# A change to a kernel

A Trainium2 kernel in Tile. Each change is traced through the code before it is run; then its result is given, and at the end why.

## The inputs

From the reference program:

~~~python
D_MODEL = 1024
BATCH = 1
SEQ = 256
DEPTH = 2
HEAD_DIM = 64
ATTN_Q_HEADS = 8
ATTN_KV_HEADS = 2
ATTN_GROUP = ATTN_Q_HEADS // ATTN_KV_HEADS
WINDOW = 128
ATTN_BLOCK = 128
ROPE_THETA = 10000.0
ATTN_WIDTH = ATTN_Q_HEADS * HEAD_DIM
KV_WIDTH = ATTN_KV_HEADS * HEAD_DIM
CONV_WIDTH = D_MODEL // 2
SHORT_CONV_K = 3
HY_SPLITS = (ATTN_WIDTH, KV_WIDTH, KV_WIDTH, CONV_WIDTH, CONV_WIDTH, CONV_WIDTH)
HY_IN_WIDTH = sum(HY_SPLITS)
HY_OUT_WIDTH = ATTN_WIDTH + CONV_WIDTH
GLA_HEADS = 4
GLA_KEY_DIM = D_MODEL // 2
GLA_VAL_DIM = D_MODEL
GLA_DK = GLA_KEY_DIM // GLA_HEADS
GLA_DV = GLA_VAL_DIM // GLA_HEADS
GLA_GATE_RANK = 16
GLA_GATE_NORMALIZER = 16.0
GLA_CHUNK = 64
GLA_SPLITS = (GLA_KEY_DIM, GLA_KEY_DIM, GLA_VAL_DIM, GLA_GATE_RANK, GLA_VAL_DIM)
GLA_IN_WIDTH = sum(GLA_SPLITS)
D_FF = 2816
FFN_CONV_K = 3
PLE_DIM = 256
MAX_POS_OFFSET = 1024
N_EVEN = (DEPTH + 1) // 2
N_ODD = DEPTH // 2
RMS_EPS = 1e-6
DEPTH_2 = 1
EPS = 1e-6
ROPE_THETA_2 = 500000.0
def setup_inputs(seed=0):
    out = dict(first_inputs(seed))
    for name, value in second_inputs(seed + 1).items():
        if name != "x":
            out[name + "_2"] = value
    return out
def setup_inputs(seed=0):
    import zlib
    import numpy as np
    out = dict(_drawn_inputs(seed))
    spreads = {}
    factors = {'ple_norm': 3.802,
     'hy_q_norm': 5.43,
     'hy_k_norm': 5.438,
     'hy_sinks': 4.496,
     'gla_gate_bias': 2.855,
     'norm_mix_g_2': 4.108,
     'da_lambda_2': 6.858,
     'da_subln_g_2': 8.0,
     'gate_bias_2': 8.0,
     'norm_mem_g_2': 8.0,
     'mem_kv_norm_g_2': 8.0,
     'norm_ffn_g_2': 28.064,
     'final_norm_g_2': 8.063}
    for name, (base, spread) in spreads.items():
        noise = np.random.default_rng([zlib.crc32(name.encode()), seed]).standard_normal(out[name].shape)
        drawn = base * np.exp(spread * noise) if base else spread * noise
        out[name] = __import__('jax').numpy.asarray(drawn.astype(out[name].dtype))
    for name, factor in factors.items():
        out[name] = (out[name] * factor).astype(out[name].dtype)
    return out
~~~

## The kernel

This version passes the check below. Parts that the changes do not touch are left out, as marked.

~~~python
import numpy as np
from contextlib import ExitStack
import concourse.bass as bass
from concourse import mybir
F32 = mybir.dt.float32
F32R = mybir.dt.float32r
BF16 = mybir.dt.bfloat16
I32 = mybir.dt.int32
U32 = mybir.dt.uint32
AF = mybir.ActivationFunctionType
OP = mybir.AluOpType
AX = mybir.AxisListType
PSUM = bass.MemoryType.PSUM
T = 256
AHEAD = 2
D = 1024
KD = 8
# ... lines 18 to 31 left out
    return np.take(w, order, axis=axis)
# ... lines 33 to 70 left out
def _pack_weights(inp):
# ... lines 72 to 83 left out
    def block(key):
# ... lines 85 to 152 left out
NSMALL = _n
# ... lines 154 to 181 left out
def _constants():
# ... lines 183 to 188 left out
    p1 = np.zeros((128, 128))
    p2 = np.zeros((128, 128))
# ... lines 191 to 204 left out
    c["wmask"] = np.concatenate([np.where(k > q, 0.0, NEG), np.where(k <= q, 0.0, NEG)], axis=1)
    gm = []
    for half in (32, 16, 8, 4, 2, 1):
        b = 2 * half
        gm.append((i[:, None] // b == i[None, :] // b) & (i[:, None] % b < half) & (i[None, :] % b >= half))
    gm.append(np.eye(128) > 0)
    c["gla"] = np.concatenate([g * 1.0 for g in gm], axis=1)
    a = np.concatenate([c[n] for n, _ in _CONST], axis=1).astype(np.float32)
    b = np.concatenate([c[n] for n, _ in _CONST2], axis=1).astype(np.float32)
    return np.ascontiguousarray(a), np.ascontiguousarray(b)
def _pack(inp):
# ... lines 216 to 222 left out
    return {
        "wts": _pack_weights(inp),
        "pu": np.ascontiguousarray(f["peer_u_2"][0]),
        "pv": np.ascontiguousarray(f["peer_v_2"][0]),
        "small": _pack_small(inp),
# ... lines 228 to 231 left out
        "p": np.concatenate([fm(f["p"][0, 0]), fm(f["p"][1, 0])], axis=1),
        "pos": np.concatenate([f["positions"], f["positions_2"]], axis=0),
        "glr": np.ascontiguousarray(glr.reshape(8, 128, 16).transpose(1, 0, 2).reshape(128, 128)),
        "gup": np.ascontiguousarray(f["gla_w_gate_up"][0]),
        "ggb": np.ascontiguousarray(f["gla_gate_bias"]),
        "ixw": np.ascontiguousarray(w2[:, 2880:2888].reshape(8, 128, 8).transpose(1, 0, 2).reshape(128, 64)),
        "lam": np.ascontiguousarray(f["da_lambda_2"].reshape(1, 256)),
        "keys": np.ascontiguousarray(keys.transpose(1, 3, 0, 2).reshape(128, 1024)),
    }
class _Kernel:
# ... lines 242 to 248 stand in the diff
        self.uid += 1
        return f"{s}_{self.uid}"
    def weight_pools(self, stack, raw_bufs, hl_bufs, side="left"):
        raw = stack.enter_context(self.tc.tile_pool(name=self.name("wraw"), bufs=raw_bufs, side=side))
        hl = stack.enter_context(self.tc.tile_pool(name=self.name("whl"), bufs=hl_bufs, side=side))
        self.wraw = self.wraw + [raw] * raw_bufs
# ... lines 255 to 261 stand in the diff
        nc = self.nc
        for i in range(len(self.parted), min(self.wi + n, len(self.plan))):
            if len(self.raw) == i:
                self.fetch()
            pool = self.whl[i % len(self.whl)]
# ... lines 267 to 273 stand in the diff
        i = self.wi
        assert self.plan[i] == key, (self.plan[i], key)
        self.ahead(1)
        self.wi += 1
        return self.parted[i]
    def start(self, gen):
        if next(gen, self) is not self:
            self.tasks.append(gen)
    def tick(self):
        for g in list(self.tasks):
            if next(g, self) is self:
                self.tasks.remove(g)
    def drain(self):
        while self.tasks:
            self.tick()
    def act(self, out, in_, func, **kw):
        nc, tc = self.nc, self.tc
        group = _SETS[func]
        nosync = mybir.DependencyInfo(mybir.DependencyClass.NoSync, mybir.DependencyReason.DATA)
        if group != self.act_set:
            ld = nc.scalar.add_instruction(
                mybir.InstLoadActFuncSet(name=nc.get_next_instruction_name(), act_func_set_id=group, ins=[], outs=[]))
            for name in self.act_users:
                tc.add_manual_dep(ld.ins, name, nosync, reason="tables in use")
            self.act_set, self.act_load, self.act_users = group, ld, []
        r = nc.scalar.activation(out, in_, func, **kw)
        tc.add_manual_dep(r.ins, self.act_load.ins.name, nosync, reason="tables loaded")
        self.act_users.append(r.ins.name)
        return r
    def mm3(self, ps, wh, wl, xh, xl, first, last):
        mm = self.nc.tensor.matmul
        mm(ps, lhsT=wh, rhs=xh, start=first, stop=False, skip_group_check=True)
        mm(ps, lhsT=wh, rhs=xl, start=False, stop=False, skip_group_check=True)
        mm(ps, lhsT=wl, rhs=xh, start=False, stop=last, skip_group_check=True)
    def mmps(self, shape=(128, 256), tag="mm"):
        return self.psum_mm.tile(list(shape), F32, tag=tag, name=self.name("mm"))
    def accps(self, shape=(128, 2, 256)):
        return self.psum_acc.tile(list(shape), F32, tag="acc", name=self.name("acc"))
    def nblock(self, xh, xl, *key):
        wh, wl = self.wblock(*key)
        ps = self.mmps()
# ... lines 315 to 323 left out
        ps = [self.mmps() for _ in range(n)]
# ... lines 325 to 349 left out
    def sm(self, key, j=0, w=1):
# ... lines 351 to 363 left out
        self.act(out, ps, AF.Ln, scale=1.0 / n, bias=self.eps[: out.shape[0]])
        self.act(out, out, AF.Exp, scale=-0.5)
    def bcast_rstd(self, pool, ssq, ones, n, tag="rstd", out=None):
        ps = self.psum_sm.tile([128, T], F32, tag="sm", name=self.name("st"))
        self.nc.tensor.matmul(ps, lhsT=ones, rhs=ssq, start=True, stop=True)
        r = pool.tile([128, T], F32, tag=tag, name=self.name("rs")) if out is None else out
# ... lines 370 to 372 left out
        ps = self.accps((128, 2))
        for tt in range(2):
            self.nc.tensor.matmul(ps[:, tt : tt + 1], lhsT=ssq[:, tt * 128 : tt * 128 + 128],
                                  rhs=self.ones[:, 0:1], start=True, stop=True)
        r = pool.tile([128, 2], F32, tag="rcol", name=self.name("rc"))
        self.rstd(r, ps[:, 0:2], D)
        return r
    def prep_tile(self, x, n, gain, ssq, xh, xl, eng=None):
# ... lines 381 to 386 left out
        return [pool.tile([128, KD, T], F32R, tag=t, name=self.name(t)) for t in ("xh", "xl")]
    def begin_norm(self, which=None):
        if which is not None:
            self.cur = which
        self.nrm = self.sets[self.cur]
        self.ssq = self.nrm.tile([128, T], F32, tag="ssq", name=self.name("ssq"))
        self.rs = self.nrm.tile([128, T], F32, tag="rstd", name=self.name("rs"))
        self.xh, self.xl = self.parts(self.nrm)
    def end_norm(self):
        self.due = self.nrm, self.ssq, self.rs
    def finish_norm(self):
        if self.due:
            pool, ssq, rs = self.due
# ... lines 400 to 412 left out
        nc.vector.tensor_scalar(ang, r, self.sm(freq), None, op0=OP.mult)
# ... lines 414 to 426 left out
        ps = self.accps((128, T))
        nc.tensor.matmul(ps, lhsT=perm, rhs=x, start=True, stop=True)
# ... lines 429 to 433 left out
    def softmax(self, pool, ps, nh, K, scale, sink=None, normalise=True):
# ... lines 435 to 437 left out
        nc.vector.tensor_reduce(mx, ps, axis=AX.X, op=OP.max)
# ... lines 439 to 447 left out
        for h in range(nh):
            self.act(e[:, h], ps[:, h], AF.Exp, bias=mx[:, h : h + 1], scale=scale,
                                 accum_out=sm_[:, h : h + 1])
# ... lines 451 to 460 left out
        ps = self.accps((128, 4, 128))
# ... lines 462 to 467 left out
    def pair_attention(self, p1, pool, q, k, v, masks, oh, ol, scale, sinks=None):
# ... lines 469 to 471 left out
        def scores(b):
            tt, g, js = banks[b]
            n, K, rows = len(js), 128 * (tt + 1), slice(64 * g, 64 * g + 64)
# ... lines 475 to 484 left out
        def turn(b):
            tt, g, js = banks[b]
            blocks = [e[b][:, i, kt * 128 : kt * 128 + 128] for i in range(len(js)) for kt in range(tt + 1)]
            pT[b] = self.transpose_bank(p1, blocks, f"pT{b}")
        def values(j):
            po = self.accps((128, T))
            for g in range(2):
                rows = slice(64 * g, 64 * g + 64)
                nc.tensor.matmul(po[rows, 0:128], lhsT=v[:, 0, rows], rhs=pT[g][:, j],
                                 start=True, stop=True, skip_group_check=True)
                p = pT[2 + 2 * (j // 2) + g]
                for kt in range(2):
                    nc.tensor.matmul(po[rows, 128:256], lhsT=v[:, kt, rows], rhs=p[:, 2 * (j % 2) + kt],
                                     start=kt == 0, stop=kt == 1, skip_group_check=True)
            self.split(oh[:, j], ol[:, j], po)
# ... lines 500 to 510 left out
    def run(self):
        nc, tc, ctx = self.nc, self.tc, self.ctx
        A = self.A
        cp = ctx.enter_context(tc.tile_pool(name="const", bufs=1))
# ... lines 515 to 524 left out
        self.last = cp.tile([128, 16], F32, name="lastg")
# ... lines 526 to 528 left out
        self.ident, self.ones, self.iota = c1[:, 0:128], c1[:, 128:256], c1[:, 256:384]
        with ExitStack() as s1:
            c2p = s1.enter_context(tc.tile_pool(name="const2", bufs=1))
            self.sets = [set_a, s1.enter_context(tc.tile_pool(name="nrmb", bufs=1))]
            self.small = c2p.tile([128, NSMALL], F32, name="small")
# ... lines 534 to 580 left out
    def done(self, s):
# ... lines 582 to 585 left out
    def hy_stage(self):
        nc, tc = self.nc, self.tc
        with tc.tile_pool(name="hy1", bufs=1) as p1, tc.tile_pool(name="hy2", bufs=2) as p2, \
                tc.tile_pool(name="hy4", bufs=4) as p4:
# ... lines 590 to 643 left out
            acc = self.acc4()
# ... lines 645 to 668 left out
    def ffn_stage(self, l, next_gain):
        nc, tc = self.nc, self.tc
        with tc.tile_pool(name="ff1", bufs=1) as p1, tc.tile_pool(name="ff2", bufs=4) as p2:
# ... lines 672 to 674 left out
            acc = None
# ... lines 676 to 714 left out
        with tc.tile_pool(name="pl2", bufs=3) as p2:
# ... lines 716 to 726 left out
    def gla_stage(self):
        nc, tc = self.nc, self.tc
        with tc.tile_pool(name="gl1", bufs=1) as p1:
# ... lines 730 to 734 left out
            with tc.tile_pool(name="gl0", bufs=1) as p0, tc.tile_pool(name="gl02", bufs=2) as p02:
# ... lines 736 to 747 left out
            with tc.tile_pool(name="gl3", bufs=1) as p3, tc.tile_pool(name="gl2", bufs=2) as p2:
# ... lines 749 to 780 left out
        xh, xl, rs = self.xh, self.xl, self.rs
# ... lines 782 to 790 left out
        ps = self.accps((128, T))
# ... lines 792 to 798 left out
        for tt in range(2):
# ... lines 800 to 821 left out
        mm(ps, lhsT=xh, rhs=wh, start=first, stop=False, skip_group_check=True)
        mm(ps, lhsT=xh, rhs=wl, start=False, stop=False, skip_group_check=True)
        mm(ps, lhsT=xl, rhs=wh, start=False, stop=last, skip_group_check=True)
# ... lines 825 to 831 left out
        self.act(e, e, AF.Exp, scale=-1.0)
    def gla_scores(self, p1, p2, g, q, k, v, so, oh, ol):
# ... lines 834 to 837 left out
        def prepare(level, half):
            gv = g.rearrange("p h (n a b) -> p (h n) a b", a=2, b=half)
            d = p2.tile([128, 4, T], F32, tag="gd", name=self.name("gd"))
            dv = d.rearrange("p h (n a b) -> p (h n) a b", a=2, b=half)
            ref = gv[:, :, 0, half - 1 : half].broadcast_to([128, gv.shape[1], half])
            nc.vector.tensor_tensor(dv[:, :, 0], ref, gv[:, :, 0], op=OP.subtract)
            nc.vector.tensor_tensor(dv[:, :, 1], gv[:, :, 1], ref, op=OP.subtract)
            self.act(d, d, AF.Exp)
            ops[level] = decayed(d, d)
# ... lines 847 to 881 left out
        for tt in range(2):
# ... lines 883 to 889 left out
        for c in range(3):
            rows = slice(64 * (c % 2), 64 * (c % 2) + 64)
# ... lines 892 to 940 left out
    def mix_stage(self):
        nc, tc = self.nc, self.tc
        with tc.tile_pool(name="mx1", bufs=1) as p1, tc.tile_pool(name="mx2", bufs=2) as p2:
            xh, xl, rs = self.xh, self.xl, self.rs
# ... lines 945 to 977 left out
            rcol = self.col_rstd(p1, self.ssq)
# ... lines 979 to 1009 left out
            pv = [self.mmps((128, 512)) for _ in range(2)]
# ... lines 1011 to 1024 left out
            gate = [p1.tile([128, 8, T], F32, name="gatea"), self.pp]
# ... lines 1026 to 1033 left out
            acc = None
            pend = []
            for m in range(4):
# ... lines 1037 to 1056 left out
                for _ in range(2 if m else 0):
                    n, mh, ml = pend.pop(0)
                    if acc is None:
                        acc = self.acc4()
# ... lines 1061 to 1064 left out
    def indexer(self, p1, p2, qi, ki, iw, amask):
# ... lines 1066 to 1071 left out
        def bank(tt, jj, g):
            K = 128 * (tt + 1)
            t, rows = slice(tt * 128, tt * 128 + 128), slice(64 * g, 64 * g + 64)
# ... lines 1075 to 1083 left out
        def best(tt, rounds):
# ... lines 1085 to 1088 left out
            if rounds[-1] == 7:
                nc.vector.tensor_scalar(amask[tt], sc[tt], -2.0e38, NEG, op0=OP.is_gt, op1=OP.mult)
                own = amask[tt][:, 128 * tt :]
# ... lines 1092 to 1098 left out
    def diff_attention(self, p1, pool, q, k, v, nlam, g08, oh, ol):
# ... lines 1100 to 1102 left out
        def scores(b):
            tt, heads, m = banks[b]
            n, K, rows = len(heads), 128 * (tt + 1), slice(64 * m, 64 * m + 64)
# ... lines 1106 to 1120 left out
        room = p1.tile([128, 8, 128], F32, tag="qi", name="aTroom")
        def turn(b):
            tt, heads, _ = banks[b]
            blocks = [e[b][0][:, i, kt * 128 : kt * 128 + 128] for i in range(len(heads)) for kt in range(tt + 1)]
            aT[b] = self.transpose_bank(p1, blocks, "aT4", None if b == 4 else room[:, 2 * b : 2 * b + 4])
        def values(h):
            ps = self.accps((128, T))
            c = slice(h * 128, h * 128 + 128)
            nc.tensor.matmul(ps[:, 0:128], lhsT=v[:, 0, c], rhs=aT[0][:, h], start=True, stop=True,
                             skip_group_check=True)
            p = aT[2 + 2 * (h // 2)]
            for kt in range(2):
                nc.tensor.matmul(ps[:, 128:256], lhsT=v[:, kt, c], rhs=p[:, 2 * (h % 2) + kt], start=kt == 0,
                                 stop=kt == 1, skip_group_check=True)
            o = pool.tile([128, T], F32, tag="ru", name=self.name("dao"))
            nc.scalar.copy(o, ps)
            sq = pool.tile([128, T], F32, tag="rw", name=self.name("dasq"))
            nc.scalar.activation(sq, ps, AF.Square)
            return h, o, sq
# ... lines 1140 to 1167 left out
    def mem_stage(self):
        nc, tc = self.nc, self.tc
        with tc.tile_pool(name="me1", bufs=1) as p1, tc.tile_pool(name="me2", bufs=2) as p2:
            xh, xl, rs = self.xh, self.xl, self.rs
# ... lines 1172 to 1185 left out
            def attend():
                for t in range(6):
                    if t < 4:
# ... lines 1189 to 1194 left out
                        e[hp, tt], _ = self.softmax(p2, ps, 2, 256, 128.0 ** -0.5)
# ... lines 1196 to 1200 left out
                    yield
            self.start(attend())
            pv = [self.mmps((128, 512)) for _ in range(2)]
            for i in range(4):
                wh, wl = self.wblock("memv", i)
                for kk in range(2):
                    c = slice(kk * 512, kk * 512 + 512)
                    k8 = 2 * i + kk
                    for tt in range(2):
                        t = slice(tt * 128, tt * 128 + 128)
                        self.mm3x(pv[tt], mh[:, k8, t], ml[:, k8, t], wh[:, c], wl[:, c], k8 == 0, k8 == 7)
                self.tick()
            for tt in range(2):
                nc.scalar.activation(v[:, tt], pv[tt], AF.Copy, scale=mcol[:, tt : tt + 1])
# ... lines 1215 to 1217 left out
            for h in range(4):
                po = self.mmps()
                for tt in range(2):
                    for kt in range(2):
                        nc.tensor.matmul(po[:, tt * 128 : tt * 128 + 128], lhsT=v[:, kt, h * 128 : h * 128 + 128],
                                         rhs=PT[h // 2, tt][:, 2 * (h % 2) + kt], start=kt == 0, stop=kt == 1,
                                         skip_group_check=True)
                self.split(oh[:, h], ol[:, h], po)
            acc = self.acc4()
            for kk in range(4):
                self.kblock(acc, oh[:, kk], ol[:, kk], kk == 0, kk == 3, "memo", kk)
            self.residual(acc, self.last[:, 0:8])
    def peer_stage(self):
# ... lines 1231 to 1238 stand in the diff
            rs = self.rs
            q = p1.tile([128, KD, T], F32, tag="q", name="peerq")
# ... lines 1241 to 1361 stand in the diff
        io = po.tile([128, 128], F32, tag="junk", bufs=1, name="io")
        v.tensor_tensor(io, self.ident, self.iota, op=OP.mult)
        cols = pw.tile([128, 4], F32, name="cols")
        ip, low, high = cols[:, 0:1], cols[:, 1:2], cols[:, 2:3]
        v.tensor_reduce(ip, io, axis=AX.X, op=OP.add)
        v.tensor_reduce(low, self.ident.rearrange("p (c h r) -> p c h r", c=4, h=2)[:, :, 0], axis=AX.XY, op=OP.add)
        v.tensor_scalar(high, low, -1.0, 1.0, op0=OP.mult, op1=OP.add)
        strips = [pw.tile([128, 4, 63], F32, name=f"strip{i}") for i in range(3)]
        for t in strips:
            nc.gpsimd.memset(t, 0.0)
        rs5 = self.rs.rearrange("p (t c h r) -> p t h c r", t=2, c=4, h=2)
        gate5 = slot[:, 1].rearrange("p (t c h r) -> p t h c r", t=2, c=4, h=2)
# ... lines 1374 to 1397 stand in the diff
                for c in range(4):
                    k = 32 * c + 16 * h + r
                    keep(nc.tensor.matmul(ps[:, c], lhsT=idb[:, k : k + 1].broadcast_to([128, 128]),
# ... lines 1401 to 1407 stand in the diff
            for h in range(2):
# ... lines 1409 to 1416 stand in the diff
                    junk = po.tile([128, 128], F32, tag="junk", bufs=1, name=self.name("junk"))
                    v.scalar_tensor_tensor(junk, self.iota, slot[:, 0, t : t + 1], bank[h][:, c], op0=OP.is_equal,
                                           op1=OP.mult, accum_out=a[:, h, c : c + 1])
            v.tensor_tensor(a, a, rs5[:, tt, :, :, r], op=OP.mult)
            self.act(a, a, AF.Gelu)
            w = w5[:, tt, :, :, r]
            v.tensor_tensor(w, a, gate5[:, tt, :, :, r], op=OP.mult)
# ... lines 1424 to 1516 stand in the diff
        hs = slice(h * 16, h * 16 + 16)
        pairs = [(c, tt) for c in range(2) for tt in range(2)]
        keys = p2.tile([128, 128], F32, tag="keys", bufs=1, name=self.name("keys"))
        nc.scalar.dma_start(keys, self.A["keys"][:, h * 128 : h * 128 + 128])
        ps = [self.accps((128, 2, 128)) for _ in range(2)]
        for c, tt in pairs:
            rows = slice(64 * c, 64 * c + 64)
            nc.tensor.matmul(ps[c][:, tt], lhsT=q[rows, tt * 128 : tt * 128 + 128], rhs=keys[rows], start=True, stop=True)
        if left:
            left()
        sc = self.x[:, 0:2].rearrange("p c (t k) -> p c t k", t=2)
        for c in range(2):
            nc.scalar.copy(sc[:, c], ps[c])
        st = p2.tile([128, 2, 2, 16], F32, tag="rst", bufs=1, name=self.name("rst"))
        it = p2.tile([128, 2, 2, 16], U32, tag="rit", bufs=1, name=self.name("rit"))
        itf = p2.tile([128, 2, 2, 16], F32, tag="ritf", bufs=1, name=self.name("ritf"))
        for c, tt in pairs:
            v.max(st[:, c, tt, 0:8], sc[:, c, tt])
        yield
        for c, tt in pairs:
            v.max_index(it[:, c, tt, 0:8], st[:, c, tt, 0:8], sc[:, c, tt])
        for c, tt in pairs[:2]:
            v.match_replace(sc[:, c, tt], st[:, c, tt, 0:8], sc[:, c, tt], -3.0e38)
        yield
        for c, tt in pairs[2:]:
            v.match_replace(sc[:, c, tt], st[:, c, tt, 0:8], sc[:, c, tt], -3.0e38)
        for c, tt in pairs:
            v.max(st[:, c, tt, 8:16], sc[:, c, tt])
        cand = self.x[:, 2:4]
        for tt in range(2):
            nc.gpsimd.tensor_tensor(cand[:, tt].rearrange("p (a b) -> p a b", a=16),
                                    st[:, 0, tt].unsqueeze(2).broadcast_to([128, 16, 16]),
                                    st[:, 1, tt].unsqueeze(1).broadcast_to([128, 16, 16]), op=OP.add)
        yield
        for c, tt in pairs:
# ... lines 1552 to 1556 left out
        for tt in range(2):
            v.max(best[tt][:, 0:8], cand[:, tt])
        for tt in range(2):
            v.max_index(pos[:, tt, 0:8], best[tt][:, 0:8], cand[:, tt])
        yield
        for tt in range(2):
            v.match_replace(cand[:, tt], best[tt][:, 0:8], cand[:, tt], -3.0e38)
        for tt in range(2):
            v.max(best[tt][:, 8:16], cand[:, tt])
        yield
        for tt in range(2):
            v.max_index(pos[:, tt, 8:16], best[tt][:, 8:16], cand[:, tt])
        pij = p2.tile([128, 2, 2, 16], U32, tag="pij", bufs=1, name=self.name("pij"))
# ... lines 1570 to 1573 left out
        yield
        io = self.iota[:, 0:16].unsqueeze(1).broadcast_to([128, 16, 16])
        eq = self.x[:, 0:4].rearrange("p n (a b) -> p n a b", a=16)
        for n, (c, tt) in enumerate(pairs):
            v.tensor_tensor(eq[:, n], pf[:, c, tt].unsqueeze(2).broadcast_to([128, 16, 16]), io, op=OP.is_equal)
            nc.gpsimd.tensor_tensor(eq[:, n], eq[:, n], itf[:, c, tt].unsqueeze(1).broadcast_to([128, 16, 16]),
                                    op=OP.mult)
        yield
        def last():
            for n, (c, tt) in enumerate(pairs):
                v.tensor_reduce(tok[:, tt, c, hs], eq[:, n], axis=AX.X, op=OP.add)
        return last
    def gates(self, p2, tok, slot, idxp, idxt, jrow):
        nc = self.nc
        twice = self.x[:, 0:2].rearrange("p a b -> p (a b)")[:, 0:384].rearrange("p (c s) -> p c s", c=2)
        for tt in range(2):
            gt = tok[:, tt, 2]
# ... lines 1591 to 1593 left out
            nc.vector.tensor_tensor(gv, gv, mx.unsqueeze(2).broadcast_to([128, 8, 16]), op=OP.subtract)
            self.act(gt, gt, AF.Exp)
            sm = p2.tile([128, 8], F32, tag="gsm", name=self.name("gsm"))
            nc.vector.tensor_reduce(sm, gv, axis=AX.X, op=OP.add)
            nc.vector.reciprocal(sm, sm)
            nc.vector.tensor_tensor(gv, gv, sm.unsqueeze(2).broadcast_to([128, 8, 16]), op=OP.mult)
            for c, w in ((0, 128), (128, 64)):
                nc.scalar.copy(jrow[:, tt, c : c + w], tok[:, tt, 1, 0:w])
# ... lines 1602 to 1608 stand in the diff
            for i in range(2):
                nc.tensor.transpose(pa[:, i], twice[:, i, 64:192], self.ident)
                nc.tensor.transpose(pb[:, i], twice[:, i, 0:128], self.ident)
            nc.tensor.transpose(pa[:, 2], tok[:, tt, 0], self.ident)
            t = slice(tt * 128, tt * 128 + 128)
            for h, ps in enumerate((pa, pb)):
                for i in range(2):
                    (nc.scalar.copy if i else nc.vector.tensor_copy)(
                        slot[:, i, t].rearrange("p (c h r) -> p h c r", c=4, h=2)[:, h],
                        ps[:, i].rearrange("p (c h r) -> p h c r", c=4, h=2)[:, h])
                p = slice(64 * h, 64 * h + 64)
                nc.vector.tensor_copy(
                    idxp[p, 64 * tt : 64 * tt + 64].rearrange("p (c r) -> p c r", c=4),
                    pa[p, 2].rearrange("p (c h r) -> p h c r", c=4, h=2)[:, h])
            yield
# ... lines 1624 to 1626 left out
def kernel(**inputs):
    import concourse.bacc as _bacc
    import concourse.tile as _tile
    from concourse.bass_utils import run_bass_kernel_spmd as _run
# ... lines 1631 to 1642 left out
~~~

## The check

Each version is built for the chip and then run in the instruction-level simulator with its race detector on. The run must end, and the outputs must be finite and agree with the reference within bounds. A version can fail by a data race, a semaphore race, a deadlock, NaN or inf, wrong values, a read of memory that it has not written, or a refusal by the build. The simulator fills memory that was never written with NaN and refuses most reads of bytes that still belong to an earlier tile. Tile gives a tile its slot at its first write; tiles of one tag take their slots in the order in which the code first writes them, while other ready work may be reordered; a deadlock over slots is found when the kernel is built. The race detector takes semaphore waits and drains, with what follows from them, as order. Queue order serves between TensorE's matmuls and transposes, except in the row-tile case below; on another engine it does not order a compute instruction's write after an earlier compute instruction's read, whatever the distance. It also counts as data races, when nothing orders them, two engines on one PSUM bank and 32-partition quadrant, reads included; two matmuls from different row tiles of one tiling mode into one bank and quadrant; and two Pool instructions in which different Q7 cores both read or both write the same 16 partitions, the cores being counted from each operand's start partition. A wait on an engine's compute instruction covers its earlier compute instructions. Most reads of SBUF or PSUM bytes last written under another tensor's name are refused, padding included.

## Change 1, to the kernel above

~~~diff
--- before.py
+++ after.py
@@ -242,7 +242,7 @@
     def __init__(self, ctx, tc, A, out, stop=None):
         self.ctx, self.tc, self.nc, self.A, self.out, self.stop = ctx, tc, tc.nc, A, out, stop
         self.uid = 0
-        self.tasks, self.due = [], None
+        self.tasks, self.due, self.until = [], None, None
         self.plan, self.wi, self.raw, self.parted, self.wraw, self.whl = _weight_plan(), 0, [], [], [], []
         self.act_set, self.act_load, self.act_users = None, None, []
     def name(self, s):
@@ -255,7 +255,11 @@
         self.whl = self.whl + [hl] * hl_bufs
     def fetch(self):
         i = len(self.raw)
-        raw = self.wraw[i % len(self.wraw)].tile([128, 1024], F32, tag="raw", name=self.name("raw"))
+        if i == self.until:
+            del self.wraw[3:]
+        raw = self.wraw[i % len(self.wraw)]
+        if not isinstance(raw, bass.AP):
+            raw = raw.tile([128, 1024], F32, tag="raw", name=self.name("raw"))
         self.nc.sync.dma_start(raw, self.A["wts"][i])
         self.raw.append(raw)
     def ahead(self, n):
@@ -267,7 +271,7 @@
             hi = pool.tile([128, 1024], F32R, tag="whi", name=self.name("whi"))
             lo = pool.tile([128, 1024], F32R, tag="wlo", name=self.name("wlo"))
             b = self.plan[i]
-            beside = b[0] == "u" and 8 <= b[1] < 78 and b[1] % 5 == 4
+            beside = b[0] == "u" and 8 <= b[1] < 120 and b[1] % 5 == 4
             self.split(hi, lo, self.raw[i], nc.gpsimd if beside else nc.vector)
             self.parted.append((hi, lo))
     def wblock(self, *key):
@@ -1231,8 +1235,8 @@
         nc, tc = self.nc, self.tc
         with ExitStack() as s:
             big = s.enter_context(tc.tile_pool(name="pbig", bufs=1))
-            room = big.tile([128, 4, 32 * T], F32, name="grid")
-            grid = room.rearrange("p q (t i) -> p t q i", i=32)
+            room = big.tile([128, 8, 16 * T], F32, name="grid")
+            grid = room.rearrange("p q (t r c i) -> p t c r q i", t=2, r=16, c=8)
             p2 = s.enter_context(tc.tile_pool(name="pe2", bufs=2))
             p1 = s.enter_context(tc.tile_pool(name="pe1", bufs=1))
             xh, xl = self.xh, self.xl
@@ -1241,121 +1245,129 @@
             def use(h, ps):
                 nc.vector.tensor_tensor(q[:, h], ps, rs, op=OP.mult)
             self.nblocks(xh, xl, [("peerq", h) for h in range(8)], use)
-            htok = room[:, 3, 0:2048].rearrange("p (t d) -> p t d", t=2)
-            xg = room[:, 2, 0:2048].rearrange("p (k t) -> p k t", k=KD)
+            own = [[room[:, k, 1024 * i : 1024 * i + 1024] for i in range(4)] for k in range(8)]
+            htok = own[7][3]
+            xg = room[:, 0, 0:1024].rearrange("p (k t) -> p k t", k=KD)
             for k in range(KD):
-                nc.scalar.activation(xg[:, k], self.x[:, k], AF.Copy, scale=self.last[:, k : k + 1])
-            for tt in range(2):
-                for b in range(2):
-                    ps = self.accps((128, 4, 128))
-                    for i in range(4):
-                        nc.tensor.transpose(ps[:, i], xg[:, 4 * b + i, tt * 128 : tt * 128 + 128], self.ident)
-                    (nc.scalar.copy if b else nc.vector.tensor_copy)(
-                        htok[:, tt, 512 * b : 512 * b + 512].rearrange("p (i k) -> p i k", i=4), ps)
+                nc.scalar.activation(xg[:, k], self.x[:, k, 0:128], AF.Copy, scale=self.last[:, k : k + 1])
+            for b in range(2):
+                ps = self.accps((128, 4, 128))
+                for i in range(4):
+                    nc.tensor.transpose(ps[:, i], xg[:, 4 * b + i], self.ident)
+                (nc.scalar.copy if b else nc.vector.tensor_copy)(
+                    htok[:, 512 * b : 512 * b + 512].rearrange("p (i k) -> p i k", i=4), ps)
             rcol = self.col_rstd(p1, self.ssq)
             xd = tc.dram_tile([128, KD * T], F32, name="xspill")
             nc.scalar.dma_start(xd, self.x.rearrange("p k t -> p (k t)"))
             tok = self.x[:, 5:8].rearrange("p a b -> p (a b)").rearrange("p (t c s) -> p t c s", t=2, c=3)
             slot = p1.tile([128, 2, T], F32, name="slotT")
             idxp = p1.tile([128, 128], U32, name="idxp")
-            idxt = p1.tile([128, 2, 48], U32, name="idxt")
+            idxt = p1.tile([128, 2, 64], U32, name="idxt")
             jrow = p1.tile([128, 2, 192], BF16, name="jrow")
             base = self.wi
-            self.routed = False
-            sums = []
+            self.heads, self.scored = 0, -1
+            self.wraw = self.wraw + own[4]
+            self.until = base + 58
             def routes():
                 left = None
                 for h in range(8):
-                    left = yield from self.routing(p2, h, q[:, h], tok, left)
-                    if h == 0:
-                        def left(last=left):
+                    def before(last=left, h=h):
+                        self.scored = h
+                        if last:
                             last()
-                            self.start(self.first_head(p1, base, room, htok, rcol, tok, sums))
+                            self.heads = h
+                    left = yield from self.routing(p2, h, q[:, h], tok, before)
                 left()
                 yield from self.gates(p2, tok, slot, idxp, idxt, jrow)
-                self.routed = True
-            self.start(routes())
+            self.start(self.paced(routes(), 0.68))
+            self.start(self.two_heads(p1, base, own, htok, rcol, tok, q))
             self.nblocks(xh, xl, [("u", i) for i in range(128)],
-                         lambda i, ps: nc.scalar.copy(grid[:, :, i // 32, i % 32], ps))
+                         lambda i, ps: nc.scalar.copy(grid[:, :, :, :, i // 16, i % 16],
+                                                      ps.rearrange("p (t c r) -> p t c r", t=2, c=8)))
             assert not self.tasks
             self.wstack.close()
-            nc.scalar.dma_start(self.x.rearrange("p k t -> p (k t)"), xd)
-            self.expert_sums(s, grid, room, slot, idxp, idxt, jrow, sums[0])
+            self.expert_sums(s, grid, own, slot, idxp, idxt, jrow, q.rearrange("p (t k) n -> p t (k n)", t=2), xd)
+    def paced(self, gen, rate):
+        n = t = 0
+        while True:
+            t += 1
+            while n < t * rate:
+                if next(gen, self) is self:
+                    return
+                n += 1
+            yield
     def row_load(self, out, table, idx):
         self.nc.gpsimd.indirect_dma_start(out, None, self.A[table], bass.IndirectOffsetOnAxis(ap=idx, axis=0))
-    def first_head(self, p1, base, room, htok, rcol, tok, sums):
+    def two_heads(self, p1, base, own, htok, rcol, tok, q):
         nc = self.nc
         v = nc.vector
-        idx = p1.tile([128, 2, 16], U32, name="idx0")
-        gate = p1.tile([128, 2, 16], F32, name="gate0")
-        a = p1.tile([128, 2, 16], F32, name="act0")
-        ring = [room[:, 3, 2048 + 1024 * i : 3072 + 1024 * i] for i in range(6)]
-        ring2 = [self.x[:, 4 * i : 4 * i + 4].rearrange("p a b -> p (a b)") for i in range(2)]
-        units = [(tt, k) for tt in range(2) for k in range(16)]
-        v.scalar_tensor_tensor(idx, tok[:, :, 0, 0:16], 128.0, tok[:, :, 1, 0:16], op0=OP.mult, op1=OP.add)
-        for n in range(6):
-            tt, k = units[n]
-            self.row_load(ring[n], "pu", idx[:, tt, k : k + 1])
-        v.tensor_tensor(gate, tok[:, :, 2, 0:16], tok[:, :, 2, 0:1].broadcast_to([128, 2, 16]), op=OP.subtract)
-        self.act(gate, gate, AF.Exp)
+        idx = p1.tile([128, 32], U32, name="idx0")
+        gate = p1.tile([128, 32], F32, name="gate0")
+        a = p1.tile([128, 32], F32, name="act0")
         sm = p1.tile([128, 2], F32, name="gsum0")
-        v.tensor_reduce(sm, gate, axis=AX.X, op=OP.add)
-        v.reciprocal(sm, sm)
-        v.tensor_tensor(gate, gate, sm.unsqueeze(2).broadcast_to([128, 2, 16]), op=OP.mult)
-        yield
-        yield
-        start = self.wi
-        for n, (tt, k) in enumerate(units):
-            while (self.wi - start) * 32 < n * (base + 72 - start):
+        acc = q[:, 0:4].rearrange("p k t -> p (k t)")
+        free = [(112, r) for r in own[7][0:3]] + [(96, r) for r in own[6]]
+        at = {}
+        loaded = ready = 0
+        def block():
+            return self.wi - base
+        def load():
+            nonlocal loaded
+            while loaded < 64:
+                if loaded < 32 and ready <= loaded // 16:
+                    return
+                end = 20 + 1.45 * loaded
+                k = next((k for k, (b, _) in enumerate(free) if end < b), None)
+                if k is None:
+                    return
+                at[loaded] = free.pop(k)
+                n = loaded % 32
+                self.row_load(at[loaded][1], "pu" if loaded < 32 else "pv", idx[:, n : n + 1])
+                loaded += 1
+        def prepare():
+            nonlocal ready
+            h = ready
+            if h == 2 or self.heads <= h:
+                return
+            c = slice(16 * h, 16 * h + 16)
+            v.scalar_tensor_tensor(idx[:, c], tok[:, 0, 0, c], 128.0, tok[:, 0, 1, c], op0=OP.mult, op1=OP.add)
+            ready += 1
+            load()
+            g = gate[:, c]
+            v.tensor_scalar(g, tok[:, 0, 2, c], tok[:, 0, 2, 16 * h : 16 * h + 1], None, op0=OP.subtract)
+            self.act(g, g, AF.Exp, accum_out=sm[:, h : h + 1])
+            v.reciprocal(sm[:, h : h + 1], sm[:, h : h + 1])
+            v.tensor_scalar(g, g, sm[:, h : h + 1], None, op0=OP.mult)
+        for n in range(64):
+            while True:
+                prepare()
+                if block() >= 18 + 1.43 * n and (ready > n // 16 if n < 32 else self.scored >= 4):
+                    break
                 yield
-            row = ring[n % 6]
-            v.scalar_tensor_tensor(row, row, 1.0, htok[:, tt], op0=OP.mult, op1=OP.mult, accum_out=a[:, tt, k : k + 1])
-            if n + 6 < 32:
-                t2, k2 = units[n + 6]
-                self.row_load(row, "pu", idx[:, t2, k2 : k2 + 1])
-        v.tensor_tensor(a, a, rcol.unsqueeze(2).broadcast_to([128, 2, 16]), op=OP.mult)
-        self.act(a, a, AF.Gelu)
-        v.tensor_tensor(a, a, gate, op=OP.mult)
-        yield
-        while not self.routed:
-            yield
-        acc = p1.tile([128, 2, D], F32, tag="q", name="acctok")
-        sums.append(acc)
-        early = 14
-        rows = {}
-        def load(n):
-            tt, k = units[n]
-            rows[n] = ring[n % 6] if n < early else ring2[n % 2]
-            self.row_load(rows[n], "pv", idx[:, tt, k : k + 1])
-        for n in range(6):
-            load(n)
-        for n in range(early, early + 2):
-            load(n)
-        yield
-        yield
-        start = self.wi
-        for n, (tt, k) in enumerate(units):
-            if n < early:
-                while (self.wi - start) * early < n * (base + 94 - start):
-                    yield
-                assert self.wi - base < 95
+            if n not in at:
+                load()
+            end, row = at.pop(n)
+            assert block() < end, (n, block(), end)
+            if n < 32:
+                v.scalar_tensor_tensor(row, row, 1.0, htok, op0=OP.mult, op1=OP.mult, accum_out=a[:, n : n + 1])
             else:
-                while (self.wi - base - 95) * (32 - early) < (n - early) * 29:
-                    yield
-            w = a[:, tt, k : k + 1]
-            if k == 0:
-                v.tensor_scalar(acc[:, tt], rows[n], w, None, op0=OP.mult)
-            else:
-                v.scalar_tensor_tensor(acc[:, tt], rows[n], w, acc[:, tt], op0=OP.mult, op1=OP.add)
-            m = n + (6 if n < early else 2)
-            if m < (early if n < early else 32):
-                load(m)
-    def expert_sums(self, s, grid, room, slot, idxp, idxt, jrow, sums):
+                w = a[:, n - 32 : n - 31]
+                if n == 32:
+                    v.tensor_scalar(acc, row, w, None, op0=OP.mult)
+                else:
+                    v.scalar_tensor_tensor(acc, row, w, acc, op0=OP.mult, op1=OP.add)
+            free.append((end, row))
+            if n == 31:
+                free.append((112, htok))
+                v.tensor_scalar(a, a, rcol[:, 0:1], None, op0=OP.mult)
+                self.act(a, a, AF.Gelu)
+                v.tensor_tensor(a, a, gate, op=OP.mult)
+            load()
+    def expert_sums(self, s, grid, own, slot, idxp, idxt, jrow, sums, xd):
         nc, tc = self.nc, self.tc
         v = nc.vector
-        pv = s.enter_context(tc.tile_pool(name="pv", bufs=3, side="right"))
+        pv = s.enter_context(tc.tile_pool(name="pv", bufs=1, side="right"))
         po = s.enter_context(tc.tile_pool(name="poj", bufs=2, side="right"))
-        pools = [(pv, "v")] * 3 + [(self.nrm, "xh"), (self.nrm, "xl")]
         pw = s.enter_context(tc.tile_pool(name="pw", bufs=1, side="right"))
         idb = pw.tile([128, 128], BF16, name="idb")
         nc.scalar.copy(idb, self.ident)
@@ -1374,24 +1386,46 @@
         wT, small = (self.tmp.tile([128, T], F32, tag="sq", name=k) for k in ("wT", "wsmall"))
         w5 = wT.rearrange("p (t c h r) -> p t h c r", t=2, c=4, h=2)
         wtok = small[:, 0:128].rearrange("p (t k) -> p t k", t=2)
-        rows, onehot = {}, {}
-        taken = 0
+        diag = small[:, 128:256]
+        onehot = {}
         keep = tc.keep_in_program_order
-        def ring():
-            nonlocal taken
-            pool, tag = pools[taken % 5]
-            taken += 1
-            return pool.tile([128, 2, D], F32, tag=tag, name=self.name("vrow"))
-        def load(n):
-            rows[n] = []
-            for c in range(4):
-                if c % 2 == 0:
-                    t = ring()
-                k = 64 * (n // 16) + 16 * c + n % 16
-                self.row_load(t[:, c % 2], "pv", idxp[:, k : k + 1])
-                rows[n].append(t[:, c % 2])
+        xrows = [self.x[:, 4 * i : 4 * i + 4].rearrange("p a b -> p (a b)") for i in range(2)]
+        vrows = pv.tile([128, 6, D], F32, name="vrows")
+        free = xrows + [vrows[:, i] for i in range(6)]
+        for tag in ("xh", "xl"):
+            t = self.nrm.tile([128, 2, D], F32, tag=tag, name=self.name("vrow"))
+            free += [t[:, i] for i in range(2)]
+        units = {1: [(1, k) for k in range(64)], 0: [(0, k) for k in range(32, 64)]}
+        work = [("o", n) for n in range(16)]
+        for n in range(16):
+            work.append(("o", 16 + n))
+            work += [("u",) + u for u in units[1][4 * n : 4 * n + 4]]
+        work += [("u",) + u for u in units[0]]
+        at, nload, done = {}, 0, 0
+        def load():
+            nonlocal nload
+            while nload < len(work):
+                w = work[nload]
+                if w[0] == "o":
+                    if len(free) < 4:
+                        return
+                    at[w] = [free.pop(0) for _ in range(4)]
+                    tt, r = 1 - w[1] // 16, w[1] % 16
+                    for c, row in enumerate(at[w]):
+                        k = 64 * tt + 16 * c + r
+                        self.row_load(row, "pv", idxp[:, k : k + 1])
+                else:
+                    if not free:
+                        return
+                    at[w] = free.pop(0)
+                    self.row_load(at[w], "pv", idxt[:, w[1], w[2] : w[2] + 1])
+                nload += 1
+        def release(*rows):
+            for r in rows:
+                if done < 20 or not any(r is x for x in xrows):
+                    free.append(r)
         def second(n):
-            tt, r = divmod(n, 16)
+            tt, r = 1 - n // 16, n % 16
             oj = onehot[n] = po.tile([128, 2, 4, 128], F32, tag="oj", name=self.name("oj"))
             for h in range(2):
                 ps = self.mmps((128, 4, 128))
@@ -1401,7 +1435,7 @@
                                           rhs=jrow[:, tt, 64 - 64 * h : 192 - 64 * h], start=True, stop=True))
                 v.tensor_scalar(oj[:, h], ps, ip, None, op0=OP.is_equal)
         def weights(n):
-            tt, r = divmod(n, 16)
+            tt, r = 1 - n // 16, n % 16
             oj = onehot.pop(n)
             a = pw.tile([128, 2, 4], F32, tag="a8", bufs=2, name=self.name("a8"))
             bank = []
@@ -1409,8 +1443,8 @@
                 ps = self.mmps((128, 4, 128))
                 bank.append(ps)
                 for c in range(4):
-                    t = 128 * tt + 32 * c + 16 * h + r
-                    keep(nc.tensor.matmul(ps[:, c], lhsT=oj[:, h, c], rhs=grid[:, t], start=True, stop=True))
+                    keep(nc.tensor.matmul(ps[:, c].rearrange("p (q i) -> p q i", q=8), lhsT=oj[:, h, c],
+                                          rhs=grid[:, tt, 2 * c + h, r], start=True, stop=True))
             for h in range(2):
                 for c in range(4):
                     t = 128 * tt + 32 * c + 16 * h + r
@@ -1424,93 +1458,96 @@
             for h in range(2):
                 p = slice(64 * h, 64 * h + 64)
                 nc.scalar.copy(strips[n % 3][p, :, 31 + 16 * h], w[p, h])
-        def add(n, acc):
+            if r % 8 == 7:
+                b = 2 * tt + r // 8
+                free.extend(own[k][b] for k in range(8))
+        def add(n):
             r = n % 16
-            t = rows.pop(n)
+            rows = at.pop(("o", n))
             for hf in range(2):
                 for c in range(4):
-                    keep(nc.tensor.matmul(acc[hf][32 * c : 32 * c + 32], lhsT=strips[n % 3][:, c, 31 - r : 63 - r],
-                                          rhs=t[c][:, hf * 512 : hf * 512 + 512], start=r == 0, stop=r == 15,
+                    keep(nc.tensor.matmul(acc[n // 16][hf][32 * c : 32 * c + 32],
+                                          lhsT=strips[n % 3][:, c, 31 - r : 63 - r],
+                                          rhs=rows[c][:, hf * 512 : hf * 512 + 512], start=r == 0, stop=r == 15,
                                           skip_group_check=True))
+            release(*rows)
         def turn(tt):
-            ps = self.accps((128, 128))
+            ps = self.mmps((128, 128))
             nc.tensor.transpose(ps, wT[:, 128 * tt : 128 * tt + 128], self.ident)
             v.tensor_scalar(wtok[:, tt], ps[:, 64:128], low, None, op0=OP.mult)
             v.scalar_tensor_tensor(wtok[:, tt], ps[:, 0:64], high, wtok[:, tt], op0=OP.mult, op1=OP.add)
-        own = [room[:, k, 1024 * i : 1024 * i + 1024] for i in range(4) for k in range(4)]
-        units = [(tt, k) for tt in range(2) for k in range(48)]
-        loaded = done = 0
-        def load_units(n):
-            nonlocal loaded
-            for n in range(n):
-                if loaded < len(units):
-                    tt, k = units[loaded]
-                    self.row_load(own[loaded % 16], "pv", idxt[:, tt, k : k + 1])
-                    loaded += 1
-        def add_units(n):
-            nonlocal done
-            for n in range(n):
-                tt, k = units[done]
-                v.scalar_tensor_tensor(sums[:, tt], own[done % 16], wtok[:, tt, 16 + k : 17 + k], sums[:, tt],
-                                       op0=OP.mult, op1=OP.add)
-                done += 1
-        load(0)
-        load(1)
+        def unit(tt, k, product):
+            row, w = at.pop(("u", tt, k)), wtok[:, tt, k : k + 1]
+            if product:
+                nc.scalar.activation(diag, self.ident, AF.Copy, scale=w)
+                for hf in range(2):
+                    keep(nc.tensor.matmul(acc[1 - tt][hf], lhsT=diag, rhs=row[:, hf * 512 : hf * 512 + 512],
+                                          start=False, stop=False, skip_group_check=True))
+            elif (tt, k) == (1, 0):
+                v.tensor_scalar(sums[:, tt], row, w, None, op0=OP.mult)
+            else:
+                v.scalar_tensor_tensor(sums[:, tt], row, w, sums[:, tt], op0=OP.mult, op1=OP.add)
+            release(row)
+        load()
         second(0)
         second(1)
         weights(0)
+        acc = {}
         for n in range(32):
+            done = n
+            if n == 20:
+                free[:] = [r for r in free if not any(r is x for x in xrows)]
             if n + 2 < 32:
-                load(n + 2)
                 second(n + 2)
             if n + 1 < 32:
                 weights(n + 1)
+            load()
             if n % 16 == 0:
-                acc = [self.accps((128, 512)) for _ in range(2)]
-            add(n, acc)
+                acc[n // 16] = [self.accps((128, 512)) for _ in range(2)]
+            add(n)
+            load()
             if n % 16 == 14:
-                turn(n // 16)
-            if n % 16 == 15:
-                for hf in range(2):
-                    c = slice(hf * 512, hf * 512 + 512)
-                    v.tensor_tensor(sums[:, n // 16, c], sums[:, n // 16, c], acc[hf], op=OP.add)
-            if n == 15:
-                load_units(6)
+                turn(1 - n // 16)
             if n >= 16:
-                load_units(3)
-                add_units(3)
-        load_units(10)
-        half = lambda: ring().rearrange("p a (k t) -> p (a k) t", t=128)[:, 0:4]
-        self.finish(half, 0, sums[:, 0])
-        for n in range(48):
-            add_units(1)
-            load_units(1)
-        self.finish(half, 1, sums[:, 1])
-    def finish(self, half, tt, sums):
-        nc = self.nc
+                for k in range(4 * (n - 16), 4 * (n - 16) + 4):
+                    unit(1, k, k % 4 == 3)
+                    load()
+        assert not any(r is x for w in at.values() for r in (w if isinstance(w, list) else [w]) for x in xrows)
+        nc.scalar.dma_start(self.x.rearrange("p k t -> p (k t)"), xd)
+        load()
+        for k in range(32, 64):
+            unit(0, k, k % 3 == 1)
+            load()
+            if k == 40:
+                self.close(1, sums, acc[0])
+        self.close(0, sums, acc[1])
+    def close(self, tt, sums, acc):
+        nc = self.nc
+        for hf in range(2):
+            c = slice(hf * 512, hf * 512 + 512)
+            nc.vector.tensor_tensor(sums[:, tt, c], sums[:, tt, c], acc[hf], op=OP.add)
         t = slice(tt * 128, tt * 128 + 128)
         gain = self.last[:, 8:16]
         for b in range(2):
-            ps = self.accps((128, 4, 128))
+            ps = self.mmps((128, 4, 128))
             for i in range(4):
                 c = 128 * (4 * b + i)
-                nc.tensor.transpose(ps[:, i], sums[:, c : c + 128], self.ident)
+                nc.tensor.transpose(ps[:, i], sums[:, tt, c : c + 128], self.ident)
             nc.vector.tensor_tensor(self.x[:, 4 * b : 4 * b + 4, t], self.x[:, 4 * b : 4 * b + 4, t], ps, op=OP.add)
+        y = sums[:, tt].rearrange("p (k t) -> p k t", k=KD)
         ps = self.psum_sm.tile([128, 128], F32, tag="sm", name=self.name("st"))
         for b in range(2):
-            y = half()
-            nc.scalar.activation(y, self.x[:, 4 * b : 4 * b + 4, t], AF.Square)
+            nc.scalar.activation(y[:, 4 * b : 4 * b + 4], self.x[:, 4 * b : 4 * b + 4, t], AF.Square)
             for i in range(4):
-                nc.tensor.matmul(ps, lhsT=self.ones, rhs=y[:, i], start=b == i == 0, stop=b == 1 and i == 3)
+                nc.tensor.matmul(ps, lhsT=self.ones, rhs=y[:, 4 * b + i], start=b == i == 0, stop=b == 1 and i == 3)
         rs = self.nrm.tile([128, T], F32, tag="ssq", name=self.name("rs"))[:, 0:128]
         self.rstd(rs, ps, D)
         outv = self.out.rearrange("p (k t) -> p k t", k=KD)
         for b in range(2):
-            y = half()
             for i in range(4):
                 n = 4 * b + i
-                nc.vector.scalar_tensor_tensor(y[:, i], self.x[:, n, t], gain[:, n : n + 1], rs, op0=OP.mult, op1=OP.mult)
-            nc.sync.dma_start(outv[:, 4 * b : 4 * b + 4, t], y)
+                nc.vector.scalar_tensor_tensor(y[:, n], self.x[:, n, t], gain[:, n : n + 1], rs, op0=OP.mult, op1=OP.mult)
+            nc.sync.dma_start(outv[:, 4 * b : 4 * b + 4, t], y[:, 4 * b : 4 * b + 4])
     def routing(self, p2, h, q, tok, left):
         nc = self.nc
         v = nc.vector
@@ -1602,7 +1639,7 @@
                 nc.scalar.copy(twice[:, 0, c : c + w], tok[:, tt, 0, 0:w])
                 nc.scalar.copy(twice[:, 1, c : c + w], gt[:, 0:w])
             nc.vector.scalar_tensor_tensor(tok[:, tt, 1], tok[:, tt, 0], 128.0, tok[:, tt, 1], op0=OP.mult, op1=OP.add)
-            nc.vector.tensor_copy(idxt[:, tt], tok[:, tt, 1, 16:64])
+            nc.vector.tensor_copy(idxt[:, tt], tok[:, tt, 1, 0:64])
             nc.gpsimd.tensor_copy(tok[:, tt, 0, 0:64], tok[:, tt, 1, 64:128])
             nc.gpsimd.tensor_copy(tok[:, tt, 0, 64:128], tok[:, tt, 1, 64:128])
             pa, pb = self.accps((128, 4, 128)), self.accps((128, 4, 128))
~~~

### Trace

1. Hunks in order.
   - `__init__` adds `until`.
   - `fetch` may take an AP from `wraw` and cuts the list at `until`.
   - `beside` sends more weight splits to Pool.
   - `peer_stage` reshapes `room` to [128, 8, 4096], redefines `grid`, defines `own`, keeps `htok` for tokens 0-127 only, widens `idxt`, paces `routes` and starts `two_heads`.
   - `two_heads` replaces `first_head`: heads 0 and 1, tokens 0-127, PU then PV rows, in `own[6]` and `own[7]`.
   - `expert_sums` gets one free list of rows, reversed `tt`, a diagonal matmul into `acc`, and two open accumulators.
   - `close` replaces `finish`.
   - `gates` copies slots 0:64 into `idxt`.

2. Grid layout. 8·4096 = 32768 fp32 per partition, equal to the old 4·32·256. In `(t r c i)`, i = 4096/(2·16·8) = 16. The strides are t 2048, r 128, c 16. Block 37 goes to q=2, i=5, and the source `p (t c r)` gives token 128t+16c+r. `weights` reads `grid[:, tt, 2 * c + h, r]`, which is token 128tt+32c+16h+r, the same t as in `slot[:, 0, t : t + 1]`. The operand is [128, 8, 16] with steps 4096 and 1, matching `ps[:, c]` split as (q i). The 4096 step is under the 16-bit field of the Trainium skill's SBUF page. The layout agrees.

3. `own[k][b]` is q=k, columns 1024b on, so t=b//2 and r in eight values. `if r % 8 == 7: b = 2 * tt + r // 8` therefore frees exactly the r's already read by all q. First trip: weights(7) has tt=1, b=2. Last: weights(31) has tt=0, r=15, b=1. The row loads are emitted after those reads, so the write-after-read edge exists inside the one tile `grid`.

4. Raw weights in `own[4]`. Could a grid copy hit a raw block not yet split? Grid writes to q=4 start at u 64. AP entries stop when `i == self.until`, base+58; `fetch` runs one index at a time, so equality is met. The splits of raws up to base+57 are emitted before the copy of block 64. Fetch i and split i stand together in `ahead`, so changing the modulus makes no circular slot wait. `[128, 1024]` fits the DMA. How many pools precede the four is left out; `del self.wraw[3:]` only shortens the list and removes the APs if at least three entries came first.

5. `xg` in `room[:, 0, 0:1024]` is consumed by transposes before block 0's copy. `htok = own[7][3]` must live until n=31, and grid q=7 begins at block 112. n=31 waits for block 18+44.3, about 63. Afterwards `free.append((112, htok))` offers it. Closed.

6. Deadlines in `two_heads`. Seven rows: three ending 112, four ending 96. Load n takes a row with 20+1.45n below its end. For n=52 that is 95.4, so a 96 row is allowed; use comes at block 93 if on schedule. For n=63 it is 111.35 against 112, use at 109. The loop yields only while a unit is not yet due or its data are not ready, so a late start catches up within a tick. Can `at.pop(n)` miss? Everything before n is released before n's `load()`, so a 112 row is free at worst. Tick lines inside `nblocks` are left out; one tick per block is what the old schedule implies.

7. Is head data ready? `before` sets `heads = h` after `last()`. Head 0 counts as done when head 1 begins, at roughly step 8 of a visible seven-plus yields, tick about 12 at 0.68. Head 1 is done near tick 25, before n=16 at block 41. `scored >= 4` comes near tick 48, before n=32 at 64. `scored` is set after head 4's matmuls, so q[:, 0:4] has been read before `acc = q[:, 0:4]` is written. The whole routing, about 65 to 85 steps, ends within 128 ticks, so `assert not self.tasks` looks met; hidden yields in `routing` and `gates` are not seen.

8. Values of `two_heads`. `idx` is tok0·128+tok1 for tile 0. The gate subtracts the column 16h scalar, as the old code subtracted the first entry; `accum_out` gives the sum and `reciprocal` normalises. `gates` changes `tok` in place only later. `a` has all 32 columns before `v.tensor_scalar(a, a, rcol[:, 0:1]`. PV rows use idx n-32 and w column n-32. `n == 32` writes `acc` first, so no unwritten read.

9. Coverage. Strips give slots 64-127 for both tiles. Tile 1 units are k 0..63; tile 0 units are 32..63, plus heads 0 and 1. `wtok[:, tt, k]` is now unshifted, matching `idxt` from `tok[:, tt, 1, 0:64]`. Every slot is counted once. `sums[:, 0]` is q[:, 0:4], the same bytes as `acc`; `sums[:, 1]` is first written at (1, 0), which is not a product since 0 % 4 is not 3.

10. Row list. 2 + 6 + 4 = 12 rows hold o0, o1, o2. add(0) frees four, and `load` takes o3. At n=6 eight rows join, at n=14 eight more. Around n=20 at most 28 rows are ahead, eight per trip, so loads reach about o24. `free[:] = ...` drops x rows and `release` refuses them, so those loaded earlier are consumed by about n=24, and the assert before the reload of `self.x` holds. Every add or unit finds its entry because loads and uses share one order.

11. Accumulation. `add` starts each quadrant at r=0 in its own bank. Diagonal matmuls for tt=1 come at n≥16 into `acc[0]` with `start=False`, after r=15; the bits are set in all four quadrants, so they add, per the Trainium skill's PSUM page. On the chip, its statement that `last_mm` changes nothing covers the missing stop. All have K=128, so row tiles do not differ. `diag` is rewritten by ScalarE after the earlier matmuls read it, an edge Tile makes. diagᵀ·row scales row p by w[p]. Correct.

12. PSUM slots. Both `acc` pairs are open, four `acc` tiles. `acc4` with one-bank `accps` tiles for eight 256-wide outputs implies four slots; its body is left out. `turn` and `close` moved to `mmps`, so nothing asks for a fifth. turn(1) at n=14 follows weights(15), turn(0) at n=30 follows weights(31); `wT` is complete in both, and the `mm` order has no later producer before it.

13. `close`. x is reloaded from `xd` before k=32; close(1) at k=40 is after all (1, k). y reuses `sums[:, tt]` after its transposes. Each vector add has one PSUM input. Space: `vrows` 24 KiB equals the old three 8 KiB buffers; `idxt` grows 128 bytes while new names replace removed ones of the same size.

14. Pool splits up to block 120 read and write SBUF only, which is legal. Nothing found fails. The riskiest access is rows in `own[6]` and `own[7]` against later grid copies, closed by `assert block() < end`, with hidden tick spacing the residual doubt. The forecast is that the version passes.

Verdict before the run: it passes the check (chance of passing: 77 in 100).

### Result

The version passed the check. It also gave the right result on a Trainium2 chip.

## Why change 1 passed

A near version read memory that it had not written, or went out of bounds:

~~~text
RuntimeError: Attempt to read data for sbuf tensor idx0_12221 (id: 1617) accessed memory that's uninitialized
~~~

From that version to this one:

~~~diff
--- before.py
+++ after.py
@@ -1309,5 +1309,5 @@
         free = [(112, r) for r in own[7][0:3]] + [(96, r) for r in own[6]]
         at = {}
-        loaded = 0
+        loaded = ready = 0
         def block():
             return self.wi - base
@@ -1315,5 +1315,5 @@
             nonlocal loaded
             while loaded < 64:
-                if loaded < 32 and self.heads <= loaded // 16:
+                if loaded < 32 and ready <= loaded // 16:
                     return
                 end = 20 + 1.45 * loaded
@@ -1325,21 +1325,24 @@
                 self.row_load(at[loaded][1], "pu" if loaded < 32 else "pv", idx[:, n : n + 1])
                 loaded += 1
+        def prepare():
+            nonlocal ready
+            h = ready
+            if h == 2 or self.heads <= h:
+                return
+            c = slice(16 * h, 16 * h + 16)
+            v.scalar_tensor_tensor(idx[:, c], tok[:, 0, 0, c], 128.0, tok[:, 0, 1, c], op0=OP.mult, op1=OP.add)
+            ready += 1
+            load()
+            g = gate[:, c]
+            v.tensor_scalar(g, tok[:, 0, 2, c], tok[:, 0, 2, 16 * h : 16 * h + 1], None, op0=OP.subtract)
+            self.act(g, g, AF.Exp, accum_out=sm[:, h : h + 1])
+            v.reciprocal(sm[:, h : h + 1], sm[:, h : h + 1])
+            v.tensor_scalar(g, g, sm[:, h : h + 1], None, op0=OP.mult)
         for n in range(64):
-            while block() < 17 + 1.43 * n or n < 32 and self.heads <= n // 16 or n >= 32 and self.scored < 4:
-                if n % 16 == 0 and n < 32 and self.heads > n // 16 and not at:
+            while True:
+                prepare()
+                if block() >= 18 + 1.43 * n and (ready > n // 16 if n < 32 else self.scored >= 4):
                     break
                 yield
-            if n in (0, 16):
-                h = n // 16
-                c = slice(16 * h, 16 * h + 16)
-                v.scalar_tensor_tensor(idx[:, c], tok[:, 0, 0, c], 128.0, tok[:, 0, 1, c], op0=OP.mult, op1=OP.add)
-                load()
-                g = gate[:, c]
-                v.tensor_scalar(g, tok[:, 0, 2, c], tok[:, 0, 2, 16 * h : 16 * h + 1], None, op0=OP.subtract)
-                self.act(g, g, AF.Exp, accum_out=sm[:, h : h + 1])
-                v.reciprocal(sm[:, h : h + 1], sm[:, h : h + 1])
-                v.tensor_scalar(g, g, sm[:, h : h + 1], None, op0=OP.mult)
-                for _ in range(3):
-                    yield
             if n not in at:
                 load()
~~~

The easiest break is the index column that each `row_load` in `two_heads` reads. `load()` runs ahead of the unit in hand: seven rows are free at first and each finished unit returns one, so after unit n it can ask for load n+7. Load 16, which reads `idx[:, 16:17]`, is thus possible after unit 9, well before unit 16.

In the near version the only check on the index in `load()` was `self.heads <= loaded // 16`, a sign that the head's routing had finished, while the columns of head 1 were written only at `if n in (0, 16)`. With `heads` at 2, load 16 went out before that write. The message names `idx0` as uninitialized, and only the indirect loads of `row_load` read that tile.

Here `prepare()` writes `idx[:, c]`, then does `ready += 1`, and only then calls `load()`, whose guard is `ready <= loaded // 16`. Loads 16 to 31 therefore need `ready == 2`, set after columns 16 to 31 are written. `prepare()` runs before every unit and on every waiting tick, so the second half is not tied to n = 16. PV loads come later in the same count and reuse written columns. The rule, that unwritten memory may as a rule not be read, comes from the message; the order comes from the code.

The trace in hindsight. The forecast was right, but the deciding guard was never examined: step 8 checks the formula for `idx` and the first write of `acc`, not `ready <= loaded // 16`, and step 6 tests deadlines and missing entries only. Step 14 named another access as riskiest.

Recounted: 95.4 and 111.35 for the ends, blocks 93 and 109 for their uses, 12 rows at first, 28 in flight.

Step 7's ticks 12, 25 and 48 rest on unseen yields: the seven visible ones alone give 11, 21 and 42. Step 12's four slots rest on the left-out `acc4`, and step 6 on one tick per block. The pass settles that the asserts and slots hold in this run.

To carry over. When loads are issued ahead of the unit that uses them, check that the guard counts the write of the index they read, not merely the readiness of the data from which that index will be computed.
